# A change to a kernel

A Trainium2 kernel in Tile. Each change is traced through the code before it is run; then its result is given, and at the end why.

## The inputs

From the reference program:

~~~python
D_MODEL = 1024
BATCH = 1
SEQ = 256
DEPTH = 2
CHUNK = 64
WINDOW = 128
WIN_CHUNKS = WINDOW // CHUNK
BAND = (WIN_CHUNKS + 1) * CHUNK
HEAD_DIM = 64
ATTN_WIDTH = D_MODEL // 2
N_Q_HEADS = ATTN_WIDTH // HEAD_DIM
N_KV_HEADS = N_Q_HEADS // 4
KV_WIDTH = N_KV_HEADS * HEAD_DIM
LRU_WIDTH = D_MODEL
LRU_BLOCKS = 16
LRU_BLOCK = LRU_WIDTH // LRU_BLOCKS
CONV_WIDTH = 4
LRU_C = 8.0
N_MEM = 256
MEM_HEADS = 4
MEM_WIDTH = D_MODEL // 2
MEM_HEAD_DIM = MEM_WIDTH // MEM_HEADS
N_BRANCH = 3
D_FF = 11 * D_MODEL // 4
EPS = 1e-6
IN_WIDTH = ATTN_WIDTH + 2 * KV_WIDTH + 2 * LRU_WIDTH + MEM_WIDTH + N_BRANCH * D_MODEL
kernel_name = 'hybrid_swa_rglru_memory_macaron'
~~~

The reference program's inputs, by name, type and shape:

~~~text
x: float32 [1, 256, 1024]
mem: float32 [1, 256, 1024]
ffn1_norm: float32 [2, 1024]
ffn1_w_gate: float32 [2, 1024, 2816]
ffn1_w_up: float32 [2, 1024, 2816]
ffn1_w_down: float32 [2, 2816, 1024]
mix_norm: float32 [2, 1024]
w_in: float32 [2, 1024, 6400]
gate_bias: float32 [2, 3072]
attn_sinks: float32 [2, 8]
w_attn_out: float32 [2, 512, 1024]
conv_w: float32 [2, 4, 1024]
conv_b: float32 [2, 1024]
lru_wa: float32 [2, 16, 64, 64]
lru_ba: float32 [2, 1024]
lru_wx: float32 [2, 16, 64, 64]
lru_bx: float32 [2, 1024]
lru_lambda: float32 [2, 1024]
w_lru_out: float32 [2, 1024, 1024]
mem_norm: float32 [2, 1024]
w_mem_kv: float32 [2, 1024, 1024]
w_mem_out: float32 [2, 512, 1024]
w_out: float32 [2, 1024, 1024]
ffn2_norm: float32 [2, 1024]
ffn2_w_gate: float32 [2, 1024, 2816]
ffn2_w_up: float32 [2, 1024, 2816]
ffn2_w_down: float32 [2, 2816, 1024]
final_norm: float32 [1024]
~~~

## The kernel

This version passes the check below. Parts that the changes do not touch are left out, as marked.

~~~python
import numpy as np
import concourse.bass as bass
import concourse.bacc as bacc
import concourse.tile as tile
from concourse import mybir
from concourse.bass_utils import run_bass_kernel_spmd
F32 = mybir.dt.float32
F32R = mybir.dt.float32r
I32 = mybir.dt.int32
AF = mybir.ActivationFunctionType
ALU = mybir.AluOpType
AX = mybir.AxisListType
D = 1024
S = 256
DEPTH = 2
KT = D // 128
D_FF = 2816
FT = D_FF // 128
N_MEM = 256
NQ = 8
HB = 8
EPS = 1e-6
BIG = 1e30
NBLK = 2 * 1728
NSLAB = NBLK // HB
WIN_SCALE = 0.125
MEM_SCALE = 128.0 ** -0.5
AHEAD = 3
LOAD_AHEAD = 4
C_Q, C_K, C_V, C_XR, C_YR, C_CQ, C_G = 0, 512, 640, 768, 1792, 2816, 3328
VEC8 = ("ffn1_norm", "mix_norm", "ffn2_norm", "mem_norm", "conv_b", "lru_ba", "lru_bx", "lru_lambda")
def vec_layout():
    off, n = {}, 0
    for l in range(DEPTH):
        for v in VEC8:
            off[v, l] = n
            n += 8
        off["gate_bias", l] = n
        n += 24
        off["conv_w", l] = n
        n += 32
        off["attn_sinks", l] = n
        n += 8
    off["final_norm", 0] = n
    n += 8
    return off, n
VOFF, NVEC = vec_layout()
def cols(c):
    return slice(c, c + 128)
class Halves:
    def __init__(self, t, nm, n=KT):
        self.slots = [t.big(nm, F32R, (128, 4, 2, 256)) for _ in range((n + 3) // 4)]
    def both(self, k):
        return self.slots[k // 4][:, k % 4, :, :].rearrange("p a n -> p (a n)")
    def hi(self, k, n=1):
        return self.part(k, n, 0)
    def lo(self, k, n=1):
        return self.part(k, n, 1)
    def part(self, k, n, i):
        s = self.slots[k // 4]
        return s[:, k % 4, i, :] if n == 1 else s[:, k % 4:k % 4 + n, i, :]
class Trunk:
    def __init__(self, tc, xT, memT, wpack, pk, const, outT):
        self.tc, self.nc = tc, tc.nc
        self.xT, self.memT, self.wpack, self.pkd, self.constd, self.outT = xT, memT, wpack, pk, const, outT
        self.order = []
        self.prepped = 0
        self.wtiles = {}
        self.dmaed = 0
        self.relief = 0
        self.stages = {}
        self.now = 0
        self.tasks = []
        self.uid = 0
    def name(self, s):
        self.uid += 1
        return f"{s}_{self.uid}"
    def pools(self, ctx):
        tc = self.tc
        e = ctx.enter_context
        self.pc = e(tc.tile_pool(name="const", bufs=1))
        self.pbig = e(tc.tile_pool(name="big", bufs=14))
        self.ph4 = e(tc.tile_pool(name="h4", bufs=3))
        self.ps2 = e(tc.tile_pool(name="s2", bufs=6))
        self.ps1 = e(tc.tile_pool(name="s1", bufs=3))
        self.psm = e(tc.tile_pool(name="sm", bufs=2))
        self.pst = e(tc.tile_pool(name="stage", bufs=4))
        self.phl = e(tc.tile_pool(name="hl", bufs=5))
        self.pmm = e(tc.tile_pool(name="mm", bufs=3, space=bass.MemoryType.PSUM))
        self.patt = e(tc.tile_pool(name="att", bufs=2, space=bass.MemoryType.PSUM))
    def big(self, nm, dt=F32, shape=(128, 8, 256)):
        return self.pbig.tile(list(shape), dt, tag="big", name=self.name(nm))
    def h4(self, nm, dt=F32, shape=(128, 4, 256)):
        return self.ph4.tile(list(shape), dt, tag="h4", name=self.name(nm))
    def s2(self, nm, dt=F32, shape=(128, 2, 256)):
        return self.ps2.tile(list(shape), dt, tag="s2", name=self.name(nm))
    def s1(self, nm, dt=F32, shape=(128, 256)):
        return self.ps1.tile(list(shape), dt, tag="s1", name=self.name(nm))
    def sm(self, nm, shape=(128, 4)):
        return self.psm.tile(list(shape), F32, tag="sm_" + nm, name=self.name(nm))
    def mm(self, nm):
        return self.pmm.tile([128, 2, 2, 256], F32, tag="mm", name=self.name(nm))
    def att(self, nm):
        return self.patt.tile([128, 512], F32, tag="att", name=self.name(nm))
    def vec(self, v, l, i=None, n=8):
        o = VOFF[v, l]
        return self.pk[:, o:o + n] if i is None else self.pk[:, o + i:o + i + 1]
    def at(self, delay, fn, *a):
        self.uid += 1
        self.tasks.append((self.now + delay, self.uid, lambda: fn(*a)))
    def tick(self):
        self.now += 1
        while True:
            due = sorted(t for t in self.tasks if t[0] <= self.now)
            if not due:
                return
            self.tasks.remove(due[0])
            due[0][2]()
    def flush(self):
        self.now -= 1
        self.tick()
    def load(self, n=1):
        s = self.dmaed
        self.dmaed += 1
        st = self.pst.tile([128, HB * 128], F32, tag="stage", name=f"st_{s}")
        self.stages[s] = st
        for i in range(n):
            c = slice(i * HB * 128 // n, (i + 1) * HB * 128 // n)
            self.nc.sync.dma_start(st[:, c], self.wpack[s][:, c])
            yield
    def prep(self, n=1):
# ... lines 132 to 136 left out
        st = self.stages.pop(s)
        hi = self.phl.tile([128, HB * 128], F32R, tag="hi", name=f"whi_{s}")
        lo = self.phl.tile([128, HB * 128], F32R, tag="lo", name=f"wlo_{s}")
# ... lines 140 to 142 left out
        for i in range(n):
# ... lines 144 to 146 left out
            eng.tensor_tensor(lo[:, c], st[:, c], hi[:, c].bitcast(F32), op=ALU.subtract)
            yield
    def block(self, w, l, rows, cls, n=1):
        i = len(self.order)
        s, j = divmod(i, HB)
        if j == 0:
            while self.prepped <= min(s + AHEAD, NSLAB - 1):
                list(self.prep())
            self.tick()
        for m in range(n):
            self.order.append((w, l, rows, slice(cls.start + 128 * m, cls.start + 128 * m + 128) if n > 1 else cls))
        hi, lo = self.wtiles[s]
        c = slice(j * 128, (j + n) * 128)
        return hi[:, c], lo[:, c]
    def gemm(self, out, blocks, X, ks=None):
        n = len(blocks)
        both = out.rearrange("p a n -> p (a n)")
        for k in range(n) if ks is None else ks:
            hi, lo = self.block(*blocks[k])
            mm = self.nc.tensor.matmul
            mm(both, hi, X.both(k), start=(k == 0), stop=False)
            mm(out[:, 0, :], lo, X.hi(k), start=False, stop=(k == n - 1))
    def pair(self, nm, mk, X):
        ps = self.mm(nm)
        for m in range(2):
            self.gemm(ps[:, m, :, :], mk(m), X)
        return ps
    def singles(self, nm, mk, X):
        self.relief = 2
        for m in range(2):
            ps = self.mm(nm)
            self.gemm(ps[:, 0, :, :], mk(m), X)
            yield m, ps[:, 0:1, :, :]
    def two_pairs(self, nm, mk0, mk1, X):
        ps = [self.mm(nm) for _ in range(2)]
        for ks in (range(0, KT - 2), range(KT - 2, KT)):
            for p, mk in zip(ps, (mk0, mk1)):
                self.gemm(p[:, 0, :, :], mk(0), X, ks)
        for p, mk in zip(ps, (mk0, mk1)):
            self.gemm(p[:, 1, :, :], mk(1), X)
        return ps
    def join(self, dst, ps, then=None, late=False):
        self.nc.scalar.copy(dst, ps[:, :, 1, :])
        def add():
            self.nc.vector.tensor_tensor(dst, ps[:, :, 0, :], dst, op=ALU.add)
            if then:
                then()
        add() if late else self.at(1, add)
    def split(self, src, X, k, n, delay=None):
        hi = lambda: self.nc.scalar.activation(X.hi(k, n), src, AF.Copy)
        lo = lambda: self.nc.vector.tensor_tensor(X.lo(k, n), src, X.hi(k, n).bitcast(F32), op=ALU.subtract)
        if delay is None:
            hi()
            lo()
        else:
            self.at(delay, hi)
            self.at(delay + 1, lo)
    def rstd_a(self, parts, root=False):
        nc = self.nc
        ps = self.att("stat")
        for t in range(2):
            for i, a in enumerate(parts):
                nc.tensor.matmul(ps[:, t:t + 1], a[:, 128 * t:128 * t + 128], self.ones[:, 0:1],
                                 start=(i == 0), stop=(i == len(parts) - 1))
        r, v, t = (self.sm(s, (128, 2)) for s in ("r", "v", "t"))
        V = nc.vector
        V.tensor_scalar(v, ps[:, 0:2], 1.0 / D, EPS, op0=ALU.mult, op1=ALU.add)
        if root:
            nc.scalar.activation(t, v, AF.Sqrt)
            V.reciprocal(r, t)
        else:
            V.tensor_scalar(t.bitcast(I32), v.bitcast(I32), 1, None, op0=ALU.logical_shift_right)
            V.tensor_scalar(r.bitcast(I32), t.bitcast(I32), -1, 0x5F3759DF, op0=ALU.mult, op1=ALU.add)
        for _ in range(1 if root else 3):
            V.tensor_tensor(t, r, r, op=ALU.mult)
            V.scalar_tensor_tensor(t, t, -0.5, v, op0=ALU.mult, op1=ALU.mult)
            V.scalar_tensor_tensor(r, t, 1.5, r, op0=ALU.add, op1=ALU.mult)
        dg = self.s1("dg")
        for t in range(2):
            V.tensor_scalar(dg[:, 128 * t:128 * t + 128], self.ident, r[:, t:t + 1], None, op0=ALU.mult)
        return dg
    def rstd_b(self, dg, R):
        ps = self.att("rst")
        self.nc.tensor.matmul(ps[:, 0:256], self.ones, dg, start=True, stop=True)
        self.nc.vector.tensor_copy(R, ps[:, 0:256])
    class Norm:
        def __init__(self, t, vname, l, split=True):
            self.t, self.acc, self.R, self.v, self.l, self.waiting = t, None, None, vname, l, []
            self.xs, self.sq = None, []
            if split:
                self.xs = Halves(t, "xs")
        def hi_tiles(self, x, k0, n):
            for k in range(k0, k0 + n):
                self.t.nc.scalar.activation(self.xs.hi(k), x[:, k, :], AF.Copy, scale=self.t.vec(self.v, self.l, k))
        def lo_tiles(self, x, k0, n):
            for k in range(k0, k0 + n):
                self.t.nc.vector.scalar_tensor_tensor(
                    self.xs.lo(k), x[:, k, :], self.t.vec(self.v, self.l, k), self.xs.hi(k).bitcast(F32),
                    op0=ALU.mult, op1=ALU.subtract)
        def square(self, x, p):
            t = self.t
            if self.acc is None:
                self.acc = t.ps2.tile([128, 2, 256], F32, tag="acc", name=t.name("acc"), bufs=1)
                sq = self.acc
            else:
                sq = t.s2("sq")
            self.sq.append(sq)
            t.nc.scalar.activation(sq, x[:, 2 * p:2 * p + 2, :], AF.Square)
        def add(self):
            sq = self.sq.pop(0)
            if sq is not self.acc:
                self.t.nc.vector.tensor_tensor(self.acc, self.acc, sq, op=ALU.add)
        def on_pair(self, x, p):
            t = self.t
            if self.xs is not None:
                t.at(1, self.hi_tiles, x, 2 * p, 2)
                t.at(1 if p == 2 else 2, self.lo_tiles, x, 2 * p, 2)
            t.at(1, self.square, x, p)
            t.at(3, self.add)
        def on_last(self, x, k):
            self.hi_tiles(x, k, 1)
            self.lo_tiles(x, k, 1)
            if k == KT - 1:
                self.t.at(1, self.square, x, 3)
                self.t.at(2, self.add)
        def then(self, a, b):
            self.t.at(a, self.a)
            self.t.at(b, self.b)
        def a(self):
            self.dg = self.t.rstd_a([self.acc[:, 0, :], self.acc[:, 1, :]])
        def b(self):
            self.R = self.t.ps1.tile([128, 256], F32, tag="R", name=self.t.name("R"), bufs=2)
            self.t.rstd_b(self.dg, self.R)
            self.R2 = self.R.unsqueeze(1).to_broadcast([128, 2, 256])
            for f in self.waiting:
                f()
        def when(self, f):
            if self.R is None:
                self.waiting.append(f)
            else:
                f()
    def start(self):
# ... lines 289 to 292 left out
        self.pk = self.pc.tile([128, NVEC], F32, name="pk")
        nc.scalar.dma_start(self.pk, self.pkd)
        self.x = self.big("x")
        n0 = self.Norm(self, "ffn1_norm", 0)
        ld = lambda p: nc.sync.dma_start(self.x[:, 2 * p:2 * p + 2, :], self.xT[:, 2 * p:2 * p + 2, :])
        self.cst = self.pc.tile([128, 640], F32, name="cst")
        self.ones, self.ident, self.dist = self.cst[:, 0:128], self.cst[:, 128:256], self.cst[:, 256:640]
        w0, w1 = self.load(2), self.load(2)
        for step in ((ld, 0), (next, w0), (ld, 1), (next, w0), (ld, 2), (next, w1), (next, w1), (ld, 3)):
            step[0](step[1])
        nc.sync.dma_start(self.cst, self.constd)
        def split(p):
            for k, eng in ((2 * p, nc.scalar), (2 * p + 1, nc.vector)):
                hi = n0.xs.hi(k)
                g = self.vec(n0.v, 0, k)
                if k % 2:
                    nc.vector.tensor_scalar(hi, self.x[:, k, :], g, None, op0=ALU.mult)
                else:
                    nc.scalar.activation(hi, self.x[:, k, :], AF.Copy, scale=g)
            n0.lo_tiles(self.x, 2 * p, 2)
        w0, w1 = self.prep(4), self.prep(4)
        for f, a in ((split, 0), (next, w0), (next, w0), (split, 1), (next, w0), (next, w0), (split, 2),
                     (next, w1), (next, w1), (next, w1), (next, w1), (split, 3)):
            f(a)
        for p in range(4):
            self.at(1 + p // 2, n0.square, self.x, p)
            self.at(2 + p // 2, n0.add)
        n0.then(6, 8)
        return n0
    def lru_consts(self):
        nc, V = self.nc, self.nc.vector
        lc = self.pc.tile([128, 10, 8 * DEPTH], F32, name="lc")
        col = iter(range(10))
        t = lambda nm: lc[:, next(col), :]
        y, ab, z, s, s2, w, acc = (t(f"lc{i}") for i in range(7))
        self.cv, self.cvn, self.cv2 = t("cv"), t("cvn"), t("cv2")
        for l in range(DEPTH):
            V.tensor_scalar(y[:, 8 * l:8 * l + 8], self.vec("lru_lambda", l), -1.0, None, op0=ALU.mult)
        N = 9
        def step1():
            V.scalar_tensor_tensor(ab, y, -1.0, y, op0=ALU.mult, op1=ALU.max)
            nc.scalar.activation(z, ab, AF.Exp, scale=-1.0)
        def step2():
            V.tensor_scalar(s, z, 2.0, None, op0=ALU.add)
            V.reciprocal(w, s)
            V.tensor_tensor(s, z, w, op=ALU.mult)
            V.tensor_tensor(s2, s, s, op=ALU.mult)
            V.tensor_scalar(acc, s2, 1.0 / (2 * N + 1), 1.0 / (2 * N - 1), op0=ALU.mult, op1=ALU.add)
        def series(ks):
            for k in ks:
                V.tensor_tensor(acc, acc, s2, op=ALU.mult)
                V.tensor_scalar(acc, acc, 1.0 / (2 * k + 1), None, op0=ALU.add)
        def step3():
            V.tensor_tensor(acc, acc, s, op=ALU.mult)
            V.tensor_scalar(y, y, 0.0, None, op0=ALU.max)
            V.scalar_tensor_tensor(acc, acc, 2.0, y, op0=ALU.mult, op1=ALU.add)
            V.tensor_scalar(self.cv, acc, -8.0, None, op0=ALU.mult)
            V.tensor_scalar(self.cvn, acc, 8.0, None, op0=ALU.mult)
            V.tensor_scalar(self.cv2, acc, -16.0, None, op0=ALU.mult)
        step1()
        self.at(1, step2)
        self.at(3, series, range(N - 2, N - 5, -1))
        self.at(5, series, range(N - 5, N - 8, -1))
        self.at(7, series, range(N - 8, -1, -1))
        self.at(9, step3)
    def load_mem(self):
        self.mem = self.big("mem")
        self.nc.sync.dma_start(self.mem, self.memT)
    def mem_norm(self):
        n = self.Norm(self, "mem_norm", 0, split=False)
        self.load_mem()
        for p in range(4):
            self.at(5 + p, n.square, self.mem, p)
            self.at(6 + p, n.add)
        def b():
            self.Rm = self.pc.tile([128, 256], F32, name="Rm")
            self.rstd_b(n.dg, self.Rm)
        self.at(11, n.a)
        self.at(14, b)
    def mem_split(self, l):
        m = self.mem
        n = self.Norm(self, "mem_norm", l)
        for p in range(4):
            mp = m[:, 2 * p:2 * p + 2, :]
            R2 = self.Rm.unsqueeze(1).to_broadcast([128, 2, 256])
            self.at(2 * p, lambda mp=mp: self.nc.gpsimd.tensor_tensor(mp, mp, R2, op=ALU.mult))
            self.at(2 * p + 3, n.hi_tiles, m, 2 * p, 2)
            self.at(2 * p + 4, n.lo_tiles, m, 2 * p, 2)
        self.mn = n.xs
    def ffn(self, l, w, norm, nxt, last=False):
        nc, V = self.nc, self.nc.vector
        h = Halves(self, "h", FT)
        kb = lambda nm, fp: (lambda m: [(f"{w}_{nm}", l, cols(128 * k), cols(128 * (2 * fp + m))) for k in range(KT)])
        def gate(pg):
            g = self.s2("g")
            def rest():
                V.tensor_tensor(g, g, norm.R2, op=ALU.mult)
                self.at(1, lambda: nc.scalar.activation(g, g, AF.Silu))
            self.join(g, pg, lambda: norm.when(rest))
            return g
        def up(pu, g, fp):
            u = self.s2("u")
            if fp == FT // 2 - 1:
                self.join(u, pu, late=True)
                V.tensor_tensor(u, u, norm.R2, op=ALU.mult)
                V.tensor_tensor(u, u, g, op=ALU.mult)
                self.at(1, self.split, u, h, 2 * fp, 2)
                return
            def rest():
                nc.gpsimd.tensor_tensor(u, u, norm.R2, op=ALU.mult)
                self.at(2, lambda: V.tensor_tensor(u, u, g, op=ALU.mult))
                self.split(u, h, 2 * fp, 2, delay=3)
            self.join(u, pu, lambda: norm.when(rest))
        for fp in range(FT // 2):
            if fp == 0:
                pg, pu = self.two_pairs("pgu", kb("w_gate", fp), kb("w_up", fp), norm.xs)
                g = gate(pg)
            else:
                g = gate(self.pair("pg", kb("w_gate", fp), norm.xs))
                pu = self.pair("pu", kb("w_up", fp), norm.xs)
            up(pu, g, fp)
        n = self.Norm(self, *nxt)
        down = lambda mp: (lambda m: [(f"{w}_w_down", l, cols(128 * f), cols(128 * (2 * mp + m))) for f in range(FT)])
        if last:
            return self.finish(n, down, h)
        for mp in range(3):
            self.half_step(self.x[:, 2 * mp:2 * mp + 2, :], self.pair("pd", down(mp), h))
            n.on_pair(self.x, mp)
        for m, ps in self.singles("pd", down(3), h):
            self.half_step(self.x[:, 6 + m:7 + m, :], ps)
            n.on_last(self.x, 6 + m)
        return n
    def half_step(self, xp, ps):
        for i in range(2):
            self.nc.vector.scalar_tensor_tensor(xp, ps[:, :, i, :], 0.5, xp, op0=ALU.mult, op1=ALU.add)
    def finish(self, n, down, h):
        nc, V, A, G = self.nc, self.nc.vector, self.nc.scalar, self.nc.gpsimd
        x = self.x
        g = lambda k: self.vec("final_norm", 0, k)
        xg = self.big("xg")
        def gain(p):
            for k in (2 * p, 2 * p + 1):
                A.activation(xg[:, k, :], x[:, k, :], AF.Copy, scale=g(k))
        for mp in range(3):
            self.half_step(x[:, 2 * mp:2 * mp + 2, :], self.pair("pd", down(mp), h))
            n.on_pair(x, mp)
            self.at(1, gain, mp)
        warm = self.sm("warm")
        A.activation(warm, self.ident[:, 0:4], AF.Sqrt)
        sq = self.s2("sq")
        for m, ps in self.singles("pd", down(3), h):
            k = 6 + m
            self.half_step(x[:, k:k + 1, :], ps)
            V.tensor_tensor(sq[:, m, :], x[:, k, :], x[:, k, :], op=ALU.mult)
            A.activation(xg[:, k, :], x[:, k, :], AF.Copy, scale=g(k))
        while self.tasks:
            self.tick()
        dg = self.rstd_a([n.acc[:, 0, :], n.acc[:, 1, :], sq[:, 0, :], sq[:, 1, :]], root=True)
        R = self.att("rst")[:, 0:256]
        nc.tensor.matmul(R, self.ones, dg, start=True, stop=True)
        for p in range(4):
            s = slice(2 * p, 2 * p + 2)
            V.tensor_tensor(xg[:, s, :], xg[:, s, :], R.unsqueeze(1).to_broadcast([128, 2, 256]), op=ALU.mult)
            (nc.sync, nc.scalar)[p % 2].dma_start(self.outT[:, s, :], xg[:, s, :])
    def mem_kv(self, l):
        nc = self.nc
        assert len(self.order) % 4 == 0
        self.mkv = self.big("mkv")
        kT = self.mkv[:, 0:4, :]
        v = self.mkv[:, 4:8, :].rearrange("p (t a) n -> p t (a n)", t=2)
        for p in range(2):
            ps = self.pair("mk", lambda m: [("w_mem_kv", l, cols(128 * k), cols(128 * (2 * p + m)))
                                            for k in range(KT)], self.mn)
            self.join(kT[:, 2 * p:2 * p + 2, :], ps)
        ps = self.mm("mv").rearrange("p t a n -> p t (a n)")
        for k in range(KT):
            hi, lo = self.block("w_mem_kv", l, cols(128 * k), cols(512), n=4)
            for t in range(2):
                xh, xl = (a[:, 128 * t:128 * t + 128] for a in (self.mn.hi(k), self.mn.lo(k)))
                nc.tensor.matmul(ps[:, t, :], xh, hi, start=(k == 0), stop=False)
                nc.tensor.matmul(ps[:, t, :], xh, lo, start=False, stop=False)
                nc.tensor.matmul(ps[:, t, :], xl, hi, start=False, stop=(k == KT - 1))
        for t in range(2):
            nc.scalar.copy(v[:, t, :], ps[:, t, :])
        self.mk, self.mv = kT, v
    def mix(self, l, norm, nxt):
        nc, V, A, G = self.nc, self.nc.vector, self.nc.scalar, self.nc.gpsimd
        w = lambda base, p: (lambda m: [("w_in", l, cols(128 * k), cols(base + 128 * (2 * p + m))) for k in range(KT)])
        sl = lambda p: slice(2 * p, 2 * p + 2)
        xr, xc = self.big("xr"), self.big("xc")
        xcs = Halves(self, "xcs")
        def project(dst, ps, eng=G):
            mult = lambda: eng.tensor_tensor(dst, dst, norm.R2, op=ALU.mult)
            self.join(dst, ps, lambda: norm.when(mult))
# ... lines 487 to 490 left out
            def first():
                for c in (2 * p, 2 * p + 1):
                    A.activation(xc[:, c, :], xr[:, c, :], AF.Identity, scale=tap(c, 3), bias=self.vec("conv_b", l, c))
            def others(c):
                for d in (1, 2, 3):
                    V.scalar_tensor_tensor(xc[:, c, d:], xr[:, c, :256 - d], tap(c, 3 - d), xc[:, c, d:],
                                           op0=ALU.mult, op1=ALU.add)
# ... lines 498 to 519 left out
        kv = self.ps2.tile([128, 2, 256], F32, tag="kv", name=self.name("kv"), bufs=1)
        ps = self.pair("pkv", w(C_K, 0), norm.xs)
        project(kv, ps, V)
        vt = self.ps1.tile([128, 2, 128], F32, tag="vt", name=self.name("vt"), bufs=1)
        def v_transpose():
            ps = self.att("pvt")
            for t in range(2):
                nc.tensor.transpose(ps[:, 128 * t:128 * t + 128], kv[:, 1, 128 * t:128 * t + 128], self.ident)
            A.copy(vt.rearrange("p a n -> p (a n)"), ps[:, 0:256])
        self.at(4, v_transpose)
        qcq = self.big("qcq")
# ... lines 531 to 538 left out
        def decay(c):
            cv = lambda t: t[:, 8 * l + c:8 * l + c + 1]
            e2, nth = self.s1("e2"), self.s1("nth")
            A.activation(e2, r[:, c, :], AF.Exp, scale=cv(self.cv2))
            A.activation(nth, r[:, c, :], AF.Tanh, scale=cv(self.cvn))
            A.activation(a[:, c, :], r[:, c, :], AF.Exp, scale=cv(self.cv))
            V.scalar_tensor_tensor(ms[:, c, :], e2, 1.0, nth, op0=ALU.add, op1=ALU.mult)
            G.tensor_scalar(ms[:, c, :], ms[:, c, :], 0.0, None, op0=ALU.max)
# ... lines 547 to 550 left out
        T_LRU = 21
        yr = self.big("yr")
        hv = lambda q: slice(4 * q, 4 * q + 4)
        def root(q):
            h = hv(q)
            A.activation(ms[:, h, :], ms[:, h, :], AF.Sqrt)
        def drive(q):
            h = hv(q)
            V.memset(ms[:, h, 0:1], 1.0)
            V.tensor_tensor(ms[:, h, :], ms[:, h, :], gi[:, h, :], op=ALU.mult)
        def scan(c):
            V.tensor_tensor_scan(gi[:, c, :], a[:, c, :], ms[:, c, :], 0.0, op0=ALU.mult, op1=ALU.add)
        def gelu(q):
            A.activation(yr[:, hv(q), :], yr[:, hv(q), :], AF.Gelu_apprx_tanh)
        def gated(q):
            h = hv(q)
            if q == 0:
                out["R"] = Halves(self, "R")
            V.tensor_tensor(yr[:, h, :], yr[:, h, :], gi[:, h, :], op=ALU.mult)
            self.split(yr[:, h, :], out["R"], 4 * q, 4, delay=1)
# ... lines 571 to 578 left out
        for p in range(4):
            ps = self.pair("pyr", w(C_YR, p), norm.xs)
            project(yr[:, sl(p), :], ps)
        gates = []
        def sig(g, p):
            for c in (2 * p, 2 * p + 1):
                A.activation(gates[g][:, c, :], gates[g][:, c, :], AF.Sigmoid, bias=self.vec("gate_bias", l, 8 * g + c))
# ... lines 586 to 588 left out
        for g in range(3):
            gt = self.big(f"g{g}")
            gates.append(gt)
            for p in range(4):
                ps = self.pair("pgt", w(C_G + 1024 * g, p), norm.xs)
                project(gt[:, sl(p), :], ps)
                if g == 2:
                    self.at(3, sig, g, p)
        xm = Halves(self, "m")
        while any(k not in out for k in "ACR"):
            self.tick()
        for p in range(4):
            acc = None
            for nm, gt, X, n in (("w_attn_out", gates[0], out["A"], 4), ("w_mem_out", gates[2], out["C"], 4),
                                 ("w_lru_out", gates[1], out["R"], KT)):
                rows = (lambda k: ("q", k)) if nm == "w_attn_out" else (lambda k: cols(128 * k))
                mk = lambda m: [(nm, l, rows(k), cols(128 * (2 * p + m))) for k in range(n)]
                t = self.s2("gated")
                if p == 3 and gt is gates[1]:
                    for m, ps in self.singles("pbr", mk, X):
                        tm, one = t[:, m:m + 1, :], slice(6 + m, 7 + m)
                        self.join(tm, ps, late=True)
                        V.tensor_tensor(tm, tm, gt[:, one, :], op=ALU.mult)
                        V.tensor_tensor(tm, tm, acc[:, m:m + 1, :], op=ALU.add)
                        self.split(tm[:, 0, :], xm, 6 + m, 1)
                    continue
                def gated(t=t, gt=gt, acc=acc, p=p):
                    eng = V if gt is gates[1] or p == 3 else G
                    eng.tensor_tensor(t, t, gt[:, sl(p), :], op=ALU.mult)
                    if acc is not None:
                        eng.tensor_tensor(t, t, acc, op=ALU.add)
                self.join(t, self.pair("pbr", mk, X), gated)
                acc = t
            if p < 3:
                self.split(acc, xm, 2 * p, 2, delay=2)
        n = self.Norm(self, *nxt)
        wo = lambda p: (lambda m: [("w_out", l, cols(128 * k), cols(128 * (2 * p + m))) for k in range(KT)])
        def add(k, n_, ps):
            xp = self.x[:, k:k + n_, :]
            for i in range(2):
                V.tensor_tensor(xp, ps[:, :, i, :], xp, op=ALU.add)
        for p, ps in enumerate(self.two_pairs("pwo", wo(0), wo(1), xm)):
            add(2 * p, 2, ps)
            n.on_pair(self.x, p)
        add(4, 2, self.pair("pwo", wo(2), xm))
        n.on_pair(self.x, 2)
        for m, ps in self.singles("pwo", wo(3), xm):
            add(6 + m, 1, ps)
            n.on_last(self.x, 6 + m)
        return n
    def attention_tasks(self, l, kv, vt, qcq, out):
        nc, V, A, T, G = self.nc, self.nc.vector, self.nc.scalar, self.nc.tensor, self.nc.gpsimd
        k = kv[:, 0, :]
        sinks = self.vec("attn_sinks", l)
        st = {}
        def win_scores(qt, g):
            n = 128 * (qt + 1)
            qs = slice(128 * qt, 128 * qt + 128)
            gp = slice(64 * g, 64 * g + 64)
            P = self.h4("P")
            d = self.dist[:, 0:128] if qt == 0 else self.dist[:, 128:384]
            for i in range(qt + 1):
                ps = self.att("ws").rearrange("p (a n) -> p a n", n=n)
                js = range(4) if qt == 0 else range(2 * i, 2 * i + 2)
                for j in js:
                    T.matmul(ps[:, j - js[0], :], qcq[gp, j, qs], k[gp, 0:n], start=True, stop=True)
                for j in js:
                    V.scalar_tensor_tensor(P[:, j, 0:n], d, -8.0 * 2.0 ** -(4 * g + j + 1), ps[:, j - js[0], :],
                                           op0=ALU.mult, op1=ALU.add)
            mx, ng, es, den = (self.sm(s) for s in ("mx", "ng", "es", "den"))
            sk = sinks[:, 4 * g:4 * g + 4]
            V.tensor_reduce(mx, P[:, :, 0:n], axis=AX.X, op=ALU.max)
            V.scalar_tensor_tensor(mx, mx, WIN_SCALE, sk, op0=ALU.mult, op1=ALU.max)
            V.tensor_scalar(ng, mx, -1.0, None, op0=ALU.mult)
            V.tensor_tensor(es, sk, mx, op=ALU.subtract)
            st["w", qt, g] = (P, ng, es, den)
        def win_exp(qt, g):
            n = 128 * (qt + 1)
            P, ng, es, den = st["w", qt, g]
            for j in range(4):
                A.activation(P[:, j, 0:n], P[:, j, 0:n], AF.Exp, scale=WIN_SCALE, bias=ng[:, j:j + 1],
                             accum_out=den[:, j:j + 1])
            A.activation(es, es, AF.Exp)
        def diagonals(den):
            V.reciprocal(den, den)
            dg = self.s2("dgh", F32, (128, 4, 128))
            V.tensor_tensor(dg, self.ident.unsqueeze(1).to_broadcast([128, 4, 128]),
                            den.unsqueeze(2).to_broadcast([128, 4, 128]), op=ALU.mult)
            return dg
        def win_norm(qt, g):
            P, ng, es, den = st["w", qt, g]
            V.tensor_tensor(den, den, es, op=ALU.add)
            st["w", qt, g] = (P, diagonals(den))
        def win_transpose(qt, g):
            P, dg = st.pop(("w", qt, g))
            if "P0" not in st:
                st["P0"] = self.big("PT0", F32, (128, 2, 4, 256))
                st["P1"] = self.h4("PT1", F32, (128, 2, 4, 128))
            for t in range(qt + 1):
                ps = self.att("wt").rearrange("p (a n) -> p a n", n=128)
                for j in range(4):
                    T.matmul(ps[:, j, :], P[:, j, 128 * t:128 * t + 128], dg[:, j, :], start=True, stop=True)
                A.copy(st["P0"][:, g, :, 128 * qt:128 * qt + 128] if t == 0 else st["P1"][:, g, :, :], ps)
        def win_values():
            out["A"] = Halves(self, "A", 4)
            ps = self.mm("wv").rearrange("p a b n -> p (a b) n")
            for j in range(4):
                for t in range(2):
                    for g in range(2):
                        gp = slice(64 * g, 64 * g + 64)
                        if t == 0:
                            T.matmul(ps[gp, j, :], vt[:, 0, gp], st["P0"][:, g, j, :], start=True, stop=False)
                        else:
                            T.matmul(ps[gp, j, 128:256], vt[:, 1, gp], st["P1"][:, g, j, :], start=False, stop=True)
            self.split(ps, out["A"], 0, 4, delay=0)
        def mem_scores(qt):
            qs = slice(128 * qt, 128 * qt + 128)
            ng, den = self.sm("ng"), self.sm("den")
            tiles = []
            for i in range(2):
                ps = self.att("ms").rearrange("p (a n) -> p a n", n=256)
                tiles.append(ps)
                for h in range(2):
                    T.matmul(ps[:, h, :], qcq[:, 4 + 2 * i + h, qs], self.mk[:, 2 * i + h, :], start=True, stop=True)
                V.tensor_reduce(ng[:, 2 * i:2 * i + 2], ps, axis=AX.X, op=ALU.max)
            V.tensor_scalar(ng, ng, -MEM_SCALE, None, op0=ALU.mult)
            st["m", qt] = (tiles, ng, den)
        def mem_exp(qt):
            tiles, ng, den = st["m", qt]
            P = self.h4("P")
            for h in range(4):
                A.activation(P[:, h, :], tiles[h // 2][:, h % 2, :], AF.Exp, scale=MEM_SCALE, bias=ng[:, h:h + 1],
                             accum_out=den[:, h:h + 1])
            st["m", qt] = (P, den)
        def mem_norm(qt):
            P, den = st["m", qt]
            st["m", qt] = (P, diagonals(den))
        def mem_transpose(qt):
            P, dg = st.pop(("m", qt))
            if "M" not in st:
                st["M"] = self.big("MT", F32, (128, 4, 2, 256))
            for t in range(2):
                ps = self.att("mt").rearrange("p (a n) -> p a n", n=128)
                for h in range(4):
                    T.matmul(ps[:, h, :], P[:, h, 128 * t:128 * t + 128], dg[:, h, :], start=True, stop=True)
                A.copy(st["M"][:, :, t, 128 * qt:128 * qt + 128], ps)
        def mem_values():
            out["C"] = Halves(self, "C", 4)
            ps = self.mm("mv").rearrange("p a b n -> p (a b) n")
            for h in range(4):
                for t in range(2):
                    T.matmul(ps[:, h, :], self.mv[:, t, 128 * h:128 * h + 128], st["M"][:, h, t, :],
                             start=(t == 0), stop=(t == 1))
            self.split(ps, out["C"], 0, 4, delay=0)
        for (qt, g), ts in (((0, 0), (1, 3, 4, 7)), ((0, 1), (3, 5, 6, 9)), ((1, 0), (10, 12, 13, 15)),
                            ((1, 1), (13, 15, 16, 18))):
            for t, f in zip(ts, (win_scores, win_exp, win_norm, win_transpose)):
                self.at(t, f, qt, g)
        for qt, ts in enumerate(((16, 17, 19, 22), (19, 20, 22, 24))):
            for t, f in zip(ts, (mem_scores, mem_exp, mem_norm, mem_transpose)):
                self.at(t, f, qt)
        self.at(20, win_values)
        self.at(26, mem_values)
    def run(self):
        nc = self.nc
        n = self.start()
        for l in range(DEPTH):
            if l == 0:
                self.at(10, self.mem_norm)
                self.at(26, self.mem_split, 0)
                self.at(32, self.lru_consts)
            else:
                self.at(10, self.load_mem)
                self.at(14, self.mem_split, 1)
            n = self.ffn(l, "ffn1", n, ("mix_norm", l))
            n.then(4, 6)
            self.mem_kv(l)
            n = self.mix(l, n, ("ffn2_norm", l))
            n.then(4, 6)
            last = l + 1 == DEPTH
            n = self.ffn(l, "ffn2", n, ("final_norm", 0, False) if last else ("ffn1_norm", l + 1), last)
            if not last:
                n.then(4, 6)
        assert len(self.order) == NBLK
QROWS = [np.r_[64 * j:64 * j + 64, 256 + 64 * j:256 + 64 * j + 64] for j in range(4)]
def pack_weights(order, inp):
# ... lines 775 to 788 left out
def pack_vectors(inp):
    pk = np.zeros((128, NVEC), np.float32)
    for (v, l), o in VOFF.items():
        if v == "final_norm":
            a = inp[v].reshape(8, 128).T
        elif v == "attn_sinks":
            a = np.broadcast_to(inp[v][l], (128, 8))
        else:
            a = inp[v][l].reshape(-1, 128).T
        pk[:, o:o + a.shape[1]] = a
    return pk
def constants():
    i = np.arange(256)
    dist = np.abs(i[:, None] - i[None, :]).astype(np.float32)
    qc, kc = i[:, None] // 64, i[None, :] // 64
    dist[(kc > qc) | (kc < qc - 2)] = BIG
    return np.concatenate([np.ones((128, 128)), np.eye(128), dist[:128, :128], dist[128:, :]], axis=1).astype(np.float32)
def feature_major(a):
    return np.ascontiguousarray(a.reshape(S, KT, 128).transpose(2, 1, 0))
def kernel(**inputs):
# ... lines 809 to 811 left out
    d_in = lambda nm, shape: nc.dram_tensor(nm, shape, F32, kind="ExternalInput").ap()
# ... lines 813 to 815 left out
    outT = nc.dram_tensor("outT", (128, KT, S), F32, kind="ExternalOutput").ap()
# ... lines 817 to 833 left out
~~~

## The check

Each version is built for the chip and then run in the instruction-level simulator with its race detector on. The run must end, and the outputs must be finite and agree with the reference within bounds. A version can fail by a data race, a semaphore race, a deadlock, NaN or inf, wrong values, a read of memory that it has not written, or a refusal by the build. The simulator fills memory that was never written with NaN and refuses most reads of bytes that still belong to an earlier tile. Tile gives a tile its slot at its first write; tiles of one tag take their slots in the order in which the code first writes them, while other ready work may be reordered; a deadlock over slots is found when the kernel is built.

## Change 1, to the kernel above

~~~diff
--- before.py
+++ after.py
@@ -26,7 +26,7 @@
 WIN_SCALE = 0.125
 MEM_SCALE = 128.0 ** -0.5
 AHEAD = 3
-LOAD_AHEAD = 4
+LOAD_AHEAD = 5
 C_Q, C_K, C_V, C_XR, C_YR, C_CQ, C_G = 0, 512, 640, 768, 1792, 2816, 3328
 VEC8 = ("ffn1_norm", "mix_norm", "ffn2_norm", "mem_norm", "conv_b", "lru_ba", "lru_bx", "lru_lambda")
 def vec_layout():
@@ -81,10 +81,10 @@
         self.pc = e(tc.tile_pool(name="const", bufs=1))
         self.pbig = e(tc.tile_pool(name="big", bufs=14))
         self.ph4 = e(tc.tile_pool(name="h4", bufs=3))
-        self.ps2 = e(tc.tile_pool(name="s2", bufs=6))
+        self.ps2 = e(tc.tile_pool(name="s2", bufs=4))
         self.ps1 = e(tc.tile_pool(name="s1", bufs=3))
         self.psm = e(tc.tile_pool(name="sm", bufs=2))
-        self.pst = e(tc.tile_pool(name="stage", bufs=4))
+        self.pst = e(tc.tile_pool(name="stage", bufs=5))
         self.phl = e(tc.tile_pool(name="hl", bufs=5))
         self.pmm = e(tc.tile_pool(name="mm", bufs=3, space=bass.MemoryType.PSUM))
         self.patt = e(tc.tile_pool(name="att", bufs=2, space=bass.MemoryType.PSUM))
@@ -179,11 +179,12 @@
             yield m, ps[:, 0:1, :, :]
     def two_pairs(self, nm, mk0, mk1, X):
         ps = [self.mm(nm) for _ in range(2)]
-        for ks in (range(0, KT - 2), range(KT - 2, KT)):
-            for p, mk in zip(ps, (mk0, mk1)):
-                self.gemm(p[:, 0, :, :], mk(0), X, ks)
-        for p, mk in zip(ps, (mk0, mk1)):
-            self.gemm(p[:, 1, :, :], mk(1), X)
+        early, late = range(KT - 2), range(KT - 2, KT)
+        tiles = [(p[:, m, :, :], mk(m)) for p, mk in zip(ps, (mk0, mk1)) for m in range(2)]
+        for ks in (early, late):
+            for out, blocks in tiles[:3]:
+                self.gemm(out, blocks, X, ks)
+        self.gemm(*tiles[3], X)
         return ps
     def join(self, dst, ps, then=None, late=False):
         self.nc.scalar.copy(dst, ps[:, :, 1, :])
@@ -204,8 +205,8 @@
     def rstd_a(self, parts, root=False):
         nc = self.nc
         ps = self.att("stat")
-        for t in range(2):
-            for i, a in enumerate(parts):
+        for i, a in enumerate(parts):
+            for t in range(2):
                 nc.tensor.matmul(ps[:, t:t + 1], a[:, 128 * t:128 * t + 128], self.ones[:, 0:1],
                                  start=(i == 0), stop=(i == len(parts) - 1))
         r, v, t = (self.sm(s, (128, 2)) for s in ("r", "v", "t"))
@@ -244,18 +245,21 @@
                     self.xs.lo(k), x[:, k, :], self.t.vec(self.v, self.l, k), self.xs.hi(k).bitcast(F32),
                     op0=ALU.mult, op1=ALU.subtract)
         def square(self, x, p):
+            sq = self.t.s2("sq")
+            self.sq.append(sq)
+            self.t.nc.scalar.activation(sq, x[:, 2 * p:2 * p + 2, :], AF.Square)
+        def add(self):
             t = self.t
+            parts = [self.sq[0][:, m, :] for m in range(2)]
+            self.sq.pop(0)
             if self.acc is None:
-                self.acc = t.ps2.tile([128, 2, 256], F32, tag="acc", name=t.name("acc"), bufs=1)
-                sq = self.acc
+                self.acc = t.ps1.tile([128, 256], F32, tag="acc", name=t.name("acc"), bufs=1)
             else:
-                sq = t.s2("sq")
-            self.sq.append(sq)
-            t.nc.scalar.activation(sq, x[:, 2 * p:2 * p + 2, :], AF.Square)
-        def add(self):
-            sq = self.sq.pop(0)
-            if sq is not self.acc:
-                self.t.nc.vector.tensor_tensor(self.acc, self.acc, sq, op=ALU.add)
+                parts = [self.acc] + parts
+            a = parts[0]
+            for b in parts[1:]:
+                t.nc.vector.tensor_tensor(self.acc, a, b, op=ALU.add)
+                a = self.acc
         def on_pair(self, x, p):
             t = self.t
             if self.xs is not None:
@@ -273,7 +277,7 @@
             self.t.at(a, self.a)
             self.t.at(b, self.b)
         def a(self):
-            self.dg = self.t.rstd_a([self.acc[:, 0, :], self.acc[:, 1, :]])
+            self.dg = self.t.rstd_a([self.acc])
         def b(self):
             self.R = self.t.ps1.tile([128, 256], F32, tag="R", name=self.t.name("R"), bufs=2)
             self.t.rstd_b(self.dg, self.R)
@@ -317,7 +321,7 @@
         for p in range(4):
             self.at(1 + p // 2, n0.square, self.x, p)
             self.at(2 + p // 2, n0.add)
-        n0.then(6, 8)
+        n0.then(6, 9)
         return n0
     def lru_consts(self):
         nc, V = self.nc, self.nc.vector
@@ -447,7 +451,7 @@
             A.activation(xg[:, k, :], x[:, k, :], AF.Copy, scale=g(k))
         while self.tasks:
             self.tick()
-        dg = self.rstd_a([n.acc[:, 0, :], n.acc[:, 1, :], sq[:, 0, :], sq[:, 1, :]], root=True)
+        dg = self.rstd_a([n.acc, sq[:, 0, :], sq[:, 1, :]], root=True)
         R = self.att("rst")[:, 0:256]
         nc.tensor.matmul(R, self.ones, dg, start=True, stop=True)
         for p in range(4):
@@ -641,20 +645,22 @@
         k = kv[:, 0, :]
         sinks = self.vec("attn_sinks", l)
         st = {}
-        def win_scores(qt, g):
+        def win_scores(qt, g, js):
             n = 128 * (qt + 1)
             qs = slice(128 * qt, 128 * qt + 128)
             gp = slice(64 * g, 64 * g + 64)
-            P = self.h4("P")
+            P = self.h4("P") if js[0] == 0 else st["w", qt, g]
+            st["w", qt, g] = P
             d = self.dist[:, 0:128] if qt == 0 else self.dist[:, 128:384]
-            for i in range(qt + 1):
-                ps = self.att("ws").rearrange("p (a n) -> p a n", n=n)
-                js = range(4) if qt == 0 else range(2 * i, 2 * i + 2)
-                for j in js:
-                    T.matmul(ps[:, j - js[0], :], qcq[gp, j, qs], k[gp, 0:n], start=True, stop=True)
-                for j in js:
-                    V.scalar_tensor_tensor(P[:, j, 0:n], d, -8.0 * 2.0 ** -(4 * g + j + 1), ps[:, j - js[0], :],
-                                           op0=ALU.mult, op1=ALU.add)
+            ps = self.att("ws").rearrange("p (a n) -> p a n", n=n)
+            for j in js:
+                T.matmul(ps[:, j - js[0], :], qcq[gp, j, qs], k[gp, 0:n], start=True, stop=True)
+            for j in js:
+                V.scalar_tensor_tensor(P[:, j, 0:n], d, -8.0 * 2.0 ** -(4 * g + j + 1), ps[:, j - js[0], :],
+                                       op0=ALU.mult, op1=ALU.add)
+        def win_max(qt, g):
+            n = 128 * (qt + 1)
+            P = st["w", qt, g]
             mx, ng, es, den = (self.sm(s) for s in ("mx", "ng", "es", "den"))
             sk = sinks[:, 4 * g:4 * g + 4]
             V.tensor_reduce(mx, P[:, :, 0:n], axis=AX.X, op=ALU.max)
@@ -742,7 +748,10 @@
             self.split(ps, out["C"], 0, 4, delay=0)
         for (qt, g), ts in (((0, 0), (1, 3, 4, 7)), ((0, 1), (3, 5, 6, 9)), ((1, 0), (10, 12, 13, 15)),
                             ((1, 1), (13, 15, 16, 18))):
-            for t, f in zip(ts, (win_scores, win_exp, win_norm, win_transpose)):
+            for i in range(qt + 1):
+                self.at(ts[0] + i, win_scores, qt, g, range(2 * i, 2 * i + 2) if qt else range(4))
+            self.at(ts[0] + qt, win_max, qt, g)
+            for t, f in zip(ts[1:], (win_exp, win_norm, win_transpose)):
                 self.at(t, f, qt, g)
         for qt, ts in enumerate(((16, 17, 19, 22), (19, 20, 22, 24))):
             for t, f in zip(ts, (mem_scores, mem_exp, mem_norm, mem_transpose)):
~~~

### Trace

1. Hunks in order.
- `LOAD_AHEAD` 4→5: weight staging depth, tag "stage".
- Pool "s2" bufs 6→4, pool "stage" bufs 4→5.
- `two_pairs`: three groups run split early/late, the fourth whole; "mm" banks, block order.
- `rstd_a`: loops swapped, `i` outer, `t` inner; PSUM tile "stat".
- `square`/`add`: every square goes to tag "s2"; `acc` becomes [128,256] in `ps1`.
- `a`: one part.
- `n0.then(6, 9)`: `b` one tick later.
- `finish`: three parts.
- `win_scores` split from `win_max`; schedule changed.

2. `rstd_a` from `Norm.a`. `parts=[self.acc]`, so i=0 only: t=0 writes column 0 with start and stop, t=1 writes column 1 likewise. Nothing accumulates. The second start clears written-bits, not data, so column 0 survives. Both columns are right for every `Norm.a` call.

3. `rstd_a` from `finish`. `parts=[n.acc, sq[:,0,:], sq[:,1,:]]`. `att` is [128,512] fp32, 2048 bytes, one bank. Each lhsT is 128 columns wide, so each output covers all four quadrants. The Trainium skill, "PSUM — Partial Sum Buffer", states that a first matmul clears the bits of the whole bank on the quadrants it writes, that a matmul without the flag overwrites where the bit is clear, and that matmuls complete in program order. Does one group's start hit the other's open group?
- i=0,t=0, start: bank cleared, col0 = acc part, bit0 set.
- i=0,t=1, start: bank cleared, bit0 now clear; col1 = acc part, bit1 set.
- i=1,t=0, no start: bit0 clear, col0 overwritten by the k=6 sum.
- i=1,t=1: bit1 set, adds.
- i=2: both add.

Column 0 ends with k=6 and k=7 only. `acc` holds k=0..5 from `on_pair` p=0..2. For tokens 0..127, `v` is about 2/8 of the true mean square, so `r` is about twice too large. The sum is positive, `Sqrt` and `reciprocal` stay finite. If Tile issued the t=1 start first, column 1 would lose its part instead. Either way half of `outT` is scaled wrongly on the chip, with no error raised.

4. Tag "s2" at 4 slots: can a fifth tile wait on a release that needs it? A tile is released after its last reader; a cycle needs all four held tiles to depend on the fifth, or on something queued behind it.

`start`: tick 1 squares p0,p1; tick 2 runs add, add (lower uid among due 2: add0, add1, then square p2, square p3 in uid order add0, add1, sq2, add... ) Correction: registration is sq0(1), add(2), sq1(1), add(2), sq2(2), add(3), sq3(2), add(3). Tick 2 runs add, add, sq2, sq3; tick 3 the last two adds. Each `add` finds `self.sq[0]`. Each sq is freed by an add that needs only `acc`.

5. First `ffn`, `b` at tick 9. A pair is 16 blocks, 2 ticks. `two_pairs` is 32 blocks, ticks 1–4; then g0 and u0 are written. pg1 takes ticks 5–6, g1 written; pu1 ticks 7–8, u1 written. At tick 5 both adds queue `rest`; tick 7 queues g1's. Tick 9 (first block of pg2) runs `b` (earlier uid), R exists, waiting rests run, then u1's add. So g0,u0,g1,u1 hold four slots before R. R needs `dg` (tag s1), `att` tiles and `acc`; the four sq tiles were first written earlier and are freed by their adds. No s2 slot is needed for R. g2 is written after tick 10. Silu g0 is at tick 10, `u*g` at 11, split at 12–13. g2's copy is issued before g0's last reader at tick 11, but that reader needs only g0 and u0, so a reordering of ready work frees the slot. The count is exactly full and has no cycle.

6. `mem_norm` at tick 10 squares at ticks 15–18, adds at 16–19. In the s2 order each sq follows g/u tiles of earlier fp. Those are released through R and the `h` split, neither waits on a mem sq. `acc` with bufs=1: n0's `acc` is read by `rstd_a` at tick 6, before the mem norm's first add. The mix norm's `acc` comes after tick 21's `n.a`. The chain closes in code order.

7. `mix` tail, p=3. Per p the tiles are tA, tC, tR. For p<3 tR is freed by `split(acc, xm, ...)`. At p=3: tA, tC (acc), tR in `singles`. tA is freed by `t + acc` on tC; tC is read by tR's add. At most tA, tC, tR plus the previous tR are live, and the previous tR's release needs only `xm`. `dgh` tiles also use s2: `dg` of (0,0) lives ticks 4–7, (0,1) 6–9, (1,0) 13–15, (1,1) 16–18, mem 19–22 and 22–24; two at once. In `finish`, `sq` is held until `rstd_a`; the p=2 square scheduled by `at(1, ...)` is written alongside it, and its add needs no slot. Three tiles at most. No deadlock follows from the printed lines.

8. `add`: first call `acc = sq[:,0,:] + sq[:,1,:]`; later calls `acc+sq0`, then `acc+sq1`. `acc` is written before any read. Both inputs start at partition 0, shapes [128,256]. With `n.then(4, 6)` after `on_last`, the last add is at +2, before `a` at +4.

9. `two_pairs`. An mm tile is 4096 bytes per partition, two banks; `p[:, m, :, :]` is one bank each. The three interleaved groups sit in three different banks, each starts at k==0 and stops at k==7. `self.order` records blocks in issue order and the count stays 32; `pack_weights` is partly left out. Two of three mm slots are used as before. The groups do not touch each other's bits.

10. Staging. The use of `LOAD_AHEAD` lies in the left-out lines of `prep` or `start`. Space: stage +4096, s2 −4096, `acc` 2048→1024; net −1024 bytes per partition, so the build gains room.

11. Attention schedule. qt=0: scores then `win_max` at the same tick, in uid order. (1,0): scores at 10 and 11, max at 11, exp 12. (1,1): scores 13,14, max 14, exp 15. At tick 13 `win_norm(1,0)` uses its own key. `st["w",qt,g]` holds P until `win_max` replaces it. Tag "h4" (3 slots): P(1,0) at 10, P(1,1) at 13, PT1 from tick 7's allocation first written at 15, the same order as before. Tags "sm_ng"/"sm_den" (2 slots): (1,1) is allocated at 14, (1,0) at 11, mem at 16; den(1,0) is last read at 13. All four j of `P[:, :, 0:n]` are written before the reduce. Each score matmul has start and stop, so nothing accumulates.

12. Weighing. The fault of step 3 holds on every schedule and on the chip gives finite, wrong output for 128 tokens. A slot deadlock on "s2" at four slots would come earlier, at build, but steps 4–7 found the pool full without a cycle; it stays a lesser possibility given left-out lines. The forecast is wrong values from the final norm.

Verdict before the run: it gives wrong values (chance of passing: 4 in 100).

### Result

The version deadlocked.

~~~text
DeadlockException: Deadlock detected!
Tile g_68_449 (needed by I-450, InstTensorCopy from kernel.py::190) is waiting for a slot of tag 's2' of pool 's2' (bufs=4); all of that tag's slots are held by g_31_269, g_41_341, u_33_271, u_44_389.
Tile st_18_478 (needed by I-479, InstDMACopy from kernel.py::129) is waiting for a slot of tag 'stage' of pool 'stage' (bufs=5); all of that tag's slots are held by st_13_344, st_14_367, st_15_392, st_16_423, st_17_452.
If the tiles on a line above must be live at the same time, raise bufs= for their tag or give some of them another tag.
  line 826, in kernel: with tile.TileContext(nc) as tc:
~~~

## Trying a fix

The first line names `g_68`, the third gate pair, behind `g_31`, `u_33`, `g_41` and `u_44`. Their copies follow ticks 4, 6 and 8; the fifth follows tick 10. With `n0.then(6, 9)`, `silu` is at 10 and the product that frees `g_31` at 11, behind slab 13's `prep`. The likely knot: its `hi` copy stands behind I-450, its subtraction and that product behind the copy, so `st_13` stays held and `st_18` waits. Four "s2" slots fit only if the product precedes the fifth copy. `b` at tick 8 moves it to 10 and keeps `bufs=4`; a fifth slot would use more SBUF than the passing version. The start clearing an open column, step 3's separate fault, is mended by restoring the `rstd_a` loop order.

~~~diff
--- before.py
+++ after.py
@@ -206,6 +206,6 @@
         nc = self.nc
         ps = self.att("stat")
-        for i, a in enumerate(parts):
-            for t in range(2):
+        for t in range(2):
+            for i, a in enumerate(parts):
                 nc.tensor.matmul(ps[:, t:t + 1], a[:, 128 * t:128 * t + 128], self.ones[:, 0:1],
                                  start=(i == 0), stop=(i == len(parts) - 1))
@@ -322,5 +322,5 @@
             self.at(1 + p // 2, n0.square, self.x, p)
             self.at(2 + p // 2, n0.add)
-        n0.then(6, 9)
+        n0.then(6, 8)
         return n0
     def lru_consts(self):
~~~

At the third gate copy `u_33`, `g_41` and `u_44` remain, so it takes the fourth slot. The first memory square at tick 15 also makes four; later feed-forward, branch and norm stretches stay within four. Each statistics column finishes before the other starts, so no partial sum is lost. No SBUF is added. The remaining risk is an "s2" use in the left-out lines of `mix`, or another tight wait at four slots; a pass is likely. Chance of passing: 87 in 100.

The patched version passed the check.

The run confirms that the patched version builds and agrees with the reference in the simulator; it was not run on a chip. It does not confirm the "likely knot", a guess at left-out lines of `prep`, and it tested neither hunk alone. The patch cures the slot fault. It gives up the one-tick delay of `b` and the swapped `rstd_a` loops. A fifth "s2" slot was another place, untested, at more SBUF.

## Why change 1 failed

What decides the case is a count in code order: when a tile's first write is issued, count the tiles of its tag whose last reader is not yet issued, plus the new one. If they fit in `bufs`, no first write waits for a slot on work issued after it. If they do not, a reader issued later has to come ahead of that write, and the message shows that it did not happen here.

Before the change, `bufs=6` and `n0.then(6, 8)` together left room to spare.

The hidden second fault has its own rule. The Trainium skill, "PSUM — Partial Sum Buffer", states that a first matmul clears the written-bits of the whole bank on the quadrants it writes. Two accumulation groups of several parts on the same quadrants of one bank, each with its own start, therefore have to run one after the other, as they did with `t` as the outer loop. After the change `Norm.a` passes one part; only `finish` passes more.

On a chip. The build stops while the instructions are being ordered, so no program exists and nothing reaches a chip.

The trace in hindsight. Step 5 had the right ticks and the right four tiles, then closed wrongly: "a reordering of ready work frees the slot. The count is exactly full and has no cycle." Here no reordering freed the slot, as the message shows. The step did not list what is issued between g2's copy and tick 11, although `block` prints `list(self.prep())` ahead of `self.tick()`. Its own numbers give five live tiles in code order against four slots.

Step 12 inherited the error. It ranked a build-time stop as "a lesser possibility" and forecast a fault that needs a built program.

Step 3, on interleaved accumulation groups in the "stat" bank, agrees with the Trainium skill, "PSUM — Partial Sum Buffer". Its fault was never run: the deadlock hid it, and the patched version restores the loop order.

To carry over. When a change lowers a pool's `bufs` or delays the task that releases its tiles, count the live tiles of that tag in code order at each first write. If the freeing reader is issued after the write that needs the slot and waits for work kept behind that write, treat a build deadlock as the leading risk rather than counting on reordering.
